# A change to a kernel

A Trainium2 kernel in Tile. Each change is traced through the code before it is run; then its result is given, and at the end why.

## The inputs

From the reference program:

~~~python
D_MODEL = 1024
BATCH = 1
SEQ = 512
DEPTH = 2
EXPAND = 2
MIX_WIDTH = EXPAND * D_MODEL
GMLP_WIDTH = MIX_WIDTH // 2
GMLP_GROUPS = 4
GMLP_GROUP_DIM = GMLP_WIDTH // GMLP_GROUPS
GMLP_CHUNK = 128
ATTN_WIDTH = MIX_WIDTH // 2
HEAD_DIM = 128
N_Q_HEADS = ATTN_WIDTH // HEAD_DIM
N_KV_HEADS = 2
GQA_GROUP = N_Q_HEADS // N_KV_HEADS
KV_WIDTH = N_KV_HEADS * HEAD_DIM
WINDOW = 128
ATTN_BLOCK = 128
HGRN_WIDTH = MIX_WIDTH
HGRN_HEAD_DIM = 128
HGRN_HEADS = HGRN_WIDTH // HGRN_HEAD_DIM
HGRN_CHUNK = 64
EPS = 1e-6
N_EVEN = (DEPTH + 1) // 2
N_ODD = DEPTH // 2
EVEN_SPLITS = [GMLP_WIDTH, GMLP_WIDTH, GMLP_WIDTH, ATTN_WIDTH, KV_WIDTH, KV_WIDTH, ATTN_WIDTH]
ODD_SPLITS = [HGRN_WIDTH] * 5
IN_EVEN = sum(EVEN_SPLITS)
IN_ODD = sum(ODD_SPLITS)
kernel_name = "hybrid_gmlp_swa_hgrn2_encoder"
F32 = jnp.float32
_first_inputs = setup_inputs
_narrow_inputs = setup_inputs
~~~

The reference program's inputs, by name, type and shape:

~~~text
x: float32 [1, 512, 1024]
norm_g_even: float32 [1, 1024]
w_in_even: float32 [1, 1024, 5632]
gmlp_ln_g: float32 [1, 1024]
gmlp_ln_b: float32 [1, 1024]
gmlp_w_s: float32 [1, 4, 128, 128]
gmlp_b_s: float32 [1, 4, 128]
attn_sink: float32 [1, 8]
w_out_even: float32 [1, 2048, 1024]
norm_g_odd: float32 [1, 1024]
w_in_odd: float32 [1, 1024, 10240]
hgrn_gamma_fwd: float32 [2, 2048]
hgrn_gamma_bwd: float32 [2, 2048]
hgrn_head_norm_g: float32 [1, 2048]
w_out_odd: float32 [1, 2048, 1024]
final_norm_g: float32 [1024]
~~~

## The kernel

This version passes the check below.

~~~python
from collections import deque
from contextlib import ExitStack
import concourse.bass as bass
import concourse.tile as tile
from concourse import mybir
from concourse.bass import ts
from concourse.masks import make_identity
from concourse._compat import with_exitstack
F32 = mybir.dt.float32
F32R = mybir.dt.float32r
BF16 = mybir.dt.bfloat16
I32 = mybir.dt.int32
AF = mybir.ActivationFunctionType
ALU = mybir.AluOpType
AX = mybir.AxisListType
P = 128
S = 512
NT = 4
D = 1024
KT = 8
EPS = 1e-6
HEADS = 16
NQ = 8
SCALE = 128 ** -0.5
FAR = 1e30
SLOT = 8
class Weights:
    def __init__(self, tc, pool, dma_ahead, split_ahead, raw_bufs, bufs):
        self.tc, self.nc, self.pool = tc, tc.nc, pool
        self.dma_ahead, self.split_ahead = dma_ahead, split_ahead
        self.raw_bufs, self.bufs = raw_bufs, bufs
        self.src, self.raw, self.ready = [], {}, {}
        self.n_dma = self.n_split = self.n_used = 0
    def add(self, ap):
        self.src.append(ap)
    def _dma(self):
        ap = self.src[self.n_dma]
        t = self.pool.tile(list(ap.shape), F32, tag="wraw", name="wraw", bufs=self.raw_bufs)
        self.nc.sync.dma_start(out=t, in_=ap)
        self.raw[self.n_dma] = t
        self.n_dma += 1
    def _split(self):
        i = self.n_split
        raw = self.raw.pop(i)
        hi = self.pool.tile(list(raw.shape), F32R, tag="whi", name="whi", bufs=self.bufs)
        lo = self.pool.tile(list(raw.shape), F32R, tag="wlo", name="wlo", bufs=self.bufs)
        self.nc.scalar.copy(hi, raw)
        self.nc.vector.tensor_tensor(out=lo, in0=raw, in1=hi.bitcast(F32), op=ALU.subtract)
        self.ready[i] = (hi, lo)
        self.n_split += 1
    def ahead(self, extra=0):
        n = len(self.src)
        while self.n_dma < min(n, self.n_used + self.dma_ahead + extra):
            self._dma()
        while self.n_split < min(n, self.n_used + self.split_ahead + extra):
            self._split()
    def take(self):
        self.n_used += 1
        self.ahead()
        return self.ready.pop(self.n_used - 1)
@with_exitstack
def tile_encoder(ctx, tc, x, nge, wie, lng, lnb, ws, bs, sink, woe, ngo, wio, gaf, gab, hng, woo, fng, out):
    nc = tc.nc
    x = x[0]
    out = out[0]
    wie, woe, wio, woo = wie[0], woe[0], wio[0], woo[0]
    cp = ctx.enter_context(tc.tile_pool(name="const", bufs=1))
    wp = ctx.enter_context(tc.tile_pool(name="weights", bufs=1))
    act = ctx.enter_context(tc.tile_pool(name="acts", bufs=1))
    pm = ctx.enter_context(tc.tile_pool(name="pm", bufs=4, space=bass.MemoryType.PSUM))
    pq = ctx.enter_context(tc.tile_pool(name="pq", bufs=4, space=bass.MemoryType.PSUM))
    def mm_bank():
        return pm.tile([P, 512], F32, tag="mm", name="mm")
    def sm_bank():
        return pq.tile([P, 512], F32, tag="sm", name="sm")
    W = Weights(tc, wp, dma_ahead=7, split_ahead=3, raw_bufs=4, bufs=4)
    OU, OV, OZA, OQ, OKV, OZB = 0, 1024, 2048, 3072, 4096, 4608
    def cols(w, c0, n):
        return w[:, c0:c0 + n].rearrange("(k p) n -> p k n", p=P)
    def add_tcols(w, c0):
        W.add(cols(w, c0, P))
    def add_nat(w, c0):
        for j in range(4):
            W.add(cols(w[2 * j * P:(2 * j + 2) * P], c0, 512))
    def add_out(w, k0, nk=4):
        for nh in range(2):
            for j in range(nk // 2):
                r0 = (k0 + 2 * j) * P
                W.add(cols(w[r0:r0 + 2 * P], nh * 512, 512))
    xs = []
    for t in range(NT):
        xt = act.tile([P, D], F32, tag=f"x{t}", name=f"x{t}")
        nc.sync.dma_start(out=xt, in_=x[ts(t, P), :])
        xs.append(xt)
    def bcast_row(pool, row, n, tag):
        t = pool.tile([P, n], F32, tag=tag, name=tag)
        nc.gpsimd.dma_start(out=t, in_=row.partition_broadcast(P))
        return t
    gain = bcast_row(cp, nge[0], D, "gain")
    ident = cp.tile([P, P], F32, tag="ident", name="ident")
    make_identity(nc, ident)
    mhalf = cp.tile([P, 4], F32, tag="mhalf", name="mhalf")
    nc.gpsimd.memset(mhalf, -0.5)
    small = ctx.enter_context(tc.tile_pool(name="small", bufs=4))
    def rstd_of(ss, n, scale, name):
        v = small.tile([P, n], F32, tag=name + "v", name=name + "v")
        nc.vector.tensor_scalar(out=v, in0=ss, scalar1=scale, scalar2=EPS, op0=ALU.mult, op1=ALU.add)
        r = small.tile([P, n], F32, tag=name + "r", name=name + "r")
        nc.gpsimd.tensor_tensor(out=r, in0=v, in1=mhalf[:, :n], op=ALU.pow)
        return r
    hhi = act.tile([P, KT, S], F32R, tag="hhi", name="hhi")
    hlo = act.tile([P, KT, S], F32R, tag="hlo", name="hlo")
    def norm_tile(xt, g, pool, tag="h"):
        h = pool.tile([P, D], F32, tag=tag, name="h", bufs=1)
        ss = small.tile([P, 1], F32, tag="ss", name="ss")
        nc.scalar.activation(h, xt, AF.Square, accum_out=ss)
        r = rstd_of(ss, 1, 1.0 / D, "nr")
        nc.vector.scalar_tensor_tensor(out=h, in0=xt, scalar=r, in1=g, op0=ALU.mult, op1=ALU.mult)
        return h
    def norm_to_hT(t, g, pool):
        h = norm_tile(xs[t], g, pool)
        for kq in range(2):
            ps = sm_bank()
            for j in range(4):
                nc.tensor.transpose(ps[:, ts(j, P)], h[:, ts(4 * kq + j, P)], ident)
            pv = ps.rearrange("p (j t) -> p j t", j=4)
            hv = hhi[:, 4 * kq:4 * kq + 4, ts(t, P)]
            nc.scalar.copy(hv, pv)
            nc.vector.tensor_tensor(out=hlo[:, 4 * kq:4 * kq + 4, ts(t, P)], in0=pv, in1=hv.bitcast(F32), op=ALU.subtract)
    side, waiting = [], deque()
    count = [0]
    def tick():
        while waiting and len(side) < 3:
            side.append([waiting.popleft(), 1])
        for job in list(side):
            job[1] -= 1
            if job[1] <= 0:
                try:
                    job[1] = next(job[0])
                except StopIteration:
                    side.remove(job)
    def spawn(gen, delay=1):
        if len(side) < 3:
            side.append([gen, delay])
        else:
            waiting.append(gen)
    def tick_until(cond):
        while not cond():
            assert side or waiting
            tick()
    def mm3(ps, ops):
        n = len(ops)
        for i, (l, r) in enumerate(ops):
            nc.tensor.matmul(ps, lhsT=l, rhs=r, start=(i == 0), stop=(i == n - 1))
            count[0] += 1
            if count[0] % SLOT == 0:
                tick()
    def t_block():
        whi, wlo = W.take()
        ps = mm_bank()
        ops = []
        for k in range(KT):
            ops += [(whi[:, k], hhi[:, k]), (whi[:, k], hlo[:, k]), (wlo[:, k], hhi[:, k])]
        mm3(ps, ops)
        return ps
    def nat_blocks(evac):
        pieces = [W.take() for _ in range(4)]
        for t in range(NT):
            ps = mm_bank()
            ops = []
            for k in range(KT):
                whi, wlo = pieces[k // 2]
                a, b = hhi[:, k, ts(t, P)], hlo[:, k, ts(t, P)]
                ops += [(a, whi[:, k % 2]), (a, wlo[:, k % 2]), (b, whi[:, k % 2])]
            mm3(ps, ops)
            evac(t, ps)
    def out_blocks(acat, done=None):
        nk = len(acat)
        if done is None:
            order = [(nh, t) for nh in range(2) for t in range(NT)]
        else:
            order = [(nh, t) for t in range(NT) for nh in range(2)]
        pieces = {}
        for nh, t in order:
            if nh not in pieces:
                pieces[nh] = [W.take() for _ in range(nk // 2)]
            ps = mm_bank()
            ops = []
            for k in range(nk):
                ahi, alo = acat[k]
                whi, wlo = pieces[nh][k // 2]
                a, b = ahi[:, ts(t, P)], alo[:, ts(t, P)]
                ops += [(a, whi[:, k % 2]), (a, wlo[:, k % 2]), (b, whi[:, k % 2])]
            mm3(ps, ops)
            xv = xs[t][:, ts(nh, 512)]
            nc.vector.tensor_tensor(out=xv, in0=ps, in1=xv, op=ALU.add)
            if done is not None and nh == 1:
                done(t)
    def split_act(pool, src, bufs):
        ahi = pool.tile([P, S], F32R, tag="ahi", name="ahi", bufs=bufs)
        alo = pool.tile([P, S], F32R, tag="alo", name="alo", bufs=bufs)
        nc.scalar.copy(ahi, src)
        nc.vector.tensor_tensor(out=alo, in0=src, in1=ahi.bitcast(F32), op=ALU.subtract)
        return ahi, alo
    add_nat(wie, OKV)
    add_nat(wie, OV)
    add_nat(wie, OV + 512)
    plan0 = [("head", h) for h in range(6)] + [("out", 8)] + [("head", 6), ("head", 7), ("gate", 0), ("gate", 1), ("out", 12)]
    plan0 += [("gate", c) for c in range(2, 8)] + [("out", 0), ("out", 4)]
    for kind, i in plan0:
        if kind == "head":
            add_tcols(wie, OQ + i * P)
            add_tcols(wie, OZB + i * P)
        elif kind == "gate":
            add_tcols(wie, OZA + i * P)
            add_tcols(wie, OU + i * P)
        else:
            add_out(woe, i)
    HW = 2048
    OQ1, OF1, OB1, OI1, OZ1 = 0, HW, 2 * HW, 3 * HW, 4 * HW
    for J in range(4):
        add_nat(wio, OI1 + J * 512)
        add_nat(wio, OZ1 + J * 512)
        if J:
            add_out(woo, 4 * (J - 1), 2 if J == 3 else 4)
        for h in range(4 * J, 4 * J + 4):
            add_tcols(wio, OQ1 + h * P)
            add_tcols(wio, OF1 + h * P)
            add_tcols(wio, OB1 + h * P)
    for k0 in (10, 12, 14):
        add_out(woo, k0, 2)
    with ExitStack() as c0:
        l0 = c0.enter_context(tc.tile_pool(name="l0", bufs=1, reuse_waits="tile"))
        lngb = bcast_row(l0, lng[0], D, "lngb")
        lnbb = bcast_row(l0, lnb[0], D, "lnbb")
        bsb = bcast_row(l0, bs[0].rearrange("g t -> (g t)"), 512, "bsb")
        sinkb = bcast_row(l0, sink[0], NQ, "sinkb")
        wsn = l0.tile([P, 4, P], F32, tag="wsn", name="wsn")
        nc.gpsimd.dma_start(out=wsn, in_=ws[0].rearrange("g t s -> t g s"))
        dist = l0.tile([P, 384], F32, tag="dist", name="dist")
        nc.gpsimd.iota(dist, pattern=[[1, 384]], base=-128, channel_multiplier=-1,
                       allow_small_or_imprecise_dtypes=True)
        ndist = l0.tile([P, 384], F32, tag="mxd", name="ndist", bufs=2)
        nc.vector.tensor_scalar(out=ndist, in0=dist, scalar1=-1.0, scalar2=None, op0=ALU.mult)
        nc.vector.tensor_tensor(out=dist, in0=dist, in1=ndist, op=ALU.max)
        nc.gpsimd.affine_select(out=dist, in_=dist, pattern=[[1, 384]], compare_op=ALU.is_ge,
                                fill=FAR, base=0, channel_multiplier=-1)
        nc.gpsimd.affine_select(out=dist, in_=dist, pattern=[[-1, 384]], compare_op=ALU.is_ge,
                                fill=FAR, base=256, channel_multiplier=1)
        W.ahead(1)
        for t in range(NT):
            norm_to_hT(t, gain, l0)
        wsT = l0.tile([P, 4, P], F32, tag="wsT", name="wsT")
        def prep_ws():
            ps = sm_bank()
            for g in range(4):
                nc.tensor.transpose(ps[:, ts(g, P)], wsn[:, g], ident)
            nc.scalar.copy(wsT.rearrange("p g t -> p (g t)"), ps)
        kT = l0.tile([P, 2, S], F32, tag="kT", name="kT")
        vn_kv = l0.tile([P, NT, 256], F32, tag="vkv", name="vkv")
        def evac_kv(t, ps):
            kn = l0.tile([P, 256], F32, tag="kn", name="kn", bufs=2)
            nc.scalar.copy(kn, ps[:, :256])
            nc.vector.tensor_copy(vn_kv[:, t], ps[:, 256:])
            pt = sm_bank()
            for j in range(2):
                nc.tensor.transpose(pt[:, ts(j, P)], kn[:, ts(j, P)], ident)
            nc.vector.tensor_copy(kT[:, :, ts(t, P)], pt[:, :256].rearrange("p (j t) -> p j t", j=2))
        nat_blocks(evac_kv)
        prep_ws()
        va = [l0.tile([P, D], F32, tag=f"va{t}", name=f"va{t}") for t in range(NT)]
        st = [l0.tile([P, 2, 6], F32, tag=f"st{t}", name=f"st{t}") for t in range(NT)]
        def evac_va(nh):
            def f(t, ps):
                nc.scalar.copy(va[t][:, ts(nh, 512)], ps)
                nc.vector.bn_stats(out=st[t][:, nh], in_=ps)
                if nh == 1:
                    mv = small.tile([P, 2], F32, tag="mv", name="mv")
                    nc.vector.bn_aggr(out=mv, in_=st[t])
                    r = rstd_of(mv[:, 1:2], 1, 1.0, "ln")
                    nc.vector.tensor_scalar(out=va[t], in0=va[t], scalar1=mv[:, 0:1], scalar2=r,
                                            op0=ALU.subtract, op1=ALU.mult)
                    nc.vector.tensor_tensor(out=va[t], in0=va[t], in1=lngb, op=ALU.mult)
                    nc.gpsimd.tensor_tensor(out=va[t], in0=va[t], in1=lnbb, op=ALU.add)
            return f
        nat_blocks(evac_va(0))
        nat_blocks(evac_va(1))
        acat = {}
        KEYS = {0: (0, 2), 1: (0, 3), 2: (1, 4), 3: (2, 4)}
        def attention(h, qT, zs):
            kv = h // 4
            pr = l0.tile([P, NT, 384], F32, tag="pr", name="pr", bufs=2)
            mx = small.tile([P, NT], F32, tag="mx", name="mx")
            banks = {}
            for n in range(NT):
                k0, k1 = KEYS[n]
                w = (k1 - k0) * P
                c0_ = (k0 - n + 1) * P
                if n in (0, 1, 2):
                    bank = sm_bank()
                    pv = bank[:, :w]
                    if n == 0:
                        banks[0] = bank
                else:
                    pv = banks[0][:, 256:512]
                nc.tensor.matmul(pv, lhsT=qT[:, ts(n, P)], rhs=kT[:, kv, k0 * P:k1 * P], start=True, stop=True)
                sv = pr[:, n, :w]
                nc.vector.scalar_tensor_tensor(out=sv, in0=dist[:, c0_:c0_ + w], scalar=-(2.0 ** -(h + 1)), in1=pv,
                                               op0=ALU.mult, op1=ALU.add)
                nc.vector.tensor_reduce(out=mx[:, n:n + 1], in_=sv, axis=AX.X, op=ALU.max)
            nm = small.tile([P, NT], F32, tag="nm", name="nm")
            nc.vector.tensor_scalar(out=nm, in0=mx, scalar1=sinkb[:, h:h + 1], scalar2=-1.0, op0=ALU.max, op1=ALU.mult)
            se = small.tile([P, NT], F32, tag="se", name="se")
            nc.scalar.activation(se, nm, AF.Exp, bias=sinkb[:, h:h + 1])
            sm = small.tile([P, NT], F32, tag="smx", name="smx")
            for n in range(NT):
                k0, k1 = KEYS[n]
                sv = pr[:, n, :(k1 - k0) * P]
                nc.scalar.activation(sv, sv, AF.Exp, bias=nm[:, n:n + 1], accum_out=sm[:, n:n + 1])
            nc.vector.tensor_tensor(out=sm, in0=sm, in1=se, op=ALU.add)
            rd = small.tile([P, NT], F32, tag="rd", name="rd")
            nc.vector.reciprocal(rd, sm)
            for n in range(NT):
                k0, k1 = KEYS[n]
                sv = pr[:, n, :(k1 - k0) * P]
                nc.vector.tensor_scalar(out=sv, in0=sv, scalar1=rd[:, n:n + 1], scalar2=None, op0=ALU.mult)
            yield 5
            pT = l0.tile([P, NT, 384], F32, tag="pT", name="pT", bufs=1)
            for j in range(NT):
                n0, n1 = KEYS[j]
                ps = sm_bank()
                for n in range(n0, n1):
                    nc.tensor.transpose(ps[:, ts(n - n0, P)], pr[:, n, ts(j - KEYS[n][0], P)], ident)
                w = (n1 - n0) * P
                if j % 2:
                    nc.scalar.copy(pT[:, j, :w], ps[:, :w])
                else:
                    nc.vector.tensor_copy(pT[:, j, :w], ps[:, :w])
                if j == 1:
                    yield 1
            yield 1
            po = sm_bank()
            for j in range(NT):
                n0, n1 = KEYS[j]
                nc.tensor.matmul(po[:, n0 * P:n1 * P], lhsT=vn_kv[:, j, ts(kv, P)], rhs=pT[:, j, :(n1 - n0) * P],
                                 start=(j == 0), stop=(j == NT - 1), skip_group_check=True)
            nc.vector.tensor_tensor(out=zs, in0=po, in1=zs, op=ALU.mult)
            acat[8 + h] = split_act(l0, zs, 6)
        def silu_from(ps, pool, tag, bufs, dt=F32):
            z = pool.tile([P, S], F32, tag=tag, name=tag, bufs=bufs)
            nc.scalar.activation(z, ps, AF.Sigmoid)
            nc.vector.tensor_tensor(out=z, in0=ps, in1=z, op=ALU.mult)
            return z
        def head(h):
            ps = t_block()
            qT = l0.tile([P, S], F32, tag="qT", name="qT", bufs=2)
            nc.scalar.activation(qT, ps, AF.Copy, scale=SCALE)
            ps = t_block()
            zs = silu_from(ps, l0, "zb", 2)
            spawn(attention(h, qT, zs))
        def mixer(c, zs):
            g = c // 2
            ps = sm_bank()
            for n in range(NT):
                nc.tensor.matmul(ps[:, ts(n, P)], lhsT=va[n][:, ts(c, P)], rhs=wsT[:, g], start=True, stop=True)
            mxd = l0.tile([P, NT, P], F32, tag="mxd", name="mxd", bufs=2)
            nc.vector.tensor_tensor(out=mxd, in0=ps.rearrange("p (n t) -> p n t", n=NT),
                                    in1=bsb[:, ts(g, P)].unsqueeze(1).broadcast_to([P, NT, P]), op=ALU.add)
            mv = mxd.rearrange("p n t -> p (n t)")
            nc.gpsimd.tensor_tensor(out=zs, in0=zs, in1=mv, op=ALU.mult)
            acat[c] = split_act(l0, zs, 6)
            yield 1
        def gate(c):
            ps = t_block()
            zs = silu_from(ps, l0, "za", 2)
            ps = t_block()
            nc.vector.tensor_tensor(out=zs, in0=ps, in1=zs, op=ALU.mult)
            spawn(mixer(c, zs))
        gain1 = None
        for kind, i in plan0:
            if kind == "head":
                head(i)
            elif kind == "gate":
                gate(i)
            else:
                tick_until(lambda: all(k in acat for k in range(i, i + 4)))
                done = None
                if i == 4:
                    gain1 = bcast_row(l0, ngo[0], D, "lngb")
                    done = lambda t: norm_to_hT(t, gain1, l0)
                out_blocks([acat[k] for k in range(i, i + 4)], done)
    l1 = ctx.enter_context(tc.tile_pool(name="l1", bufs=1, reuse_waits="tile"))
    rows = l1.tile([80, P], F32, tag="rows", name="rows")
    for d, gsrc in enumerate((gaf, gab)):
        nc.gpsimd.dma_start(out=rows[32 * d:32 * d + 32], in_=gsrc.rearrange("l (h d) -> (l h) d", d=P))
    nc.gpsimd.dma_start(out=rows[64:80], in_=hng[0].rearrange("(h d) -> h d", d=P))
    gm = l1.tile([P, 80], F32, tag="gm", name="gm")
    pt = sm_bank()
    nc.tensor.transpose(pt[:, :80], rows, ident[:80, :80])
    nc.vector.tensor_copy(gm, pt[:, :80])
    hg = gm[:, 64:80]
    gv = gm[:, :64].rearrange("p (d l h) -> p d l h", d=2, l=2)
    mx = l1.tile([P, 2, 1, HEADS], F32, tag="gmx", name="gmx")
    nc.vector.tensor_tensor(out=mx, in0=gv[:, :, 0:1], in1=gv[:, :, 1:2], op=ALU.max)
    nc.vector.tensor_tensor(out=gv, in0=gv, in1=mx.broadcast_to([P, 2, 2, HEADS]), op=ALU.subtract)
    nc.scalar.activation(gm[:, :64], gm[:, :64], AF.Exp)
    nc.vector.tensor_tensor(out=mx, in0=gv[:, :, 0:1], in1=gv[:, :, 1:2], op=ALU.add)
    nc.vector.reciprocal(mx, mx)
    nc.vector.tensor_tensor(out=gv, in0=gv, in1=mx.broadcast_to([P, 2, 2, HEADS]), op=ALU.mult)
    lb = l1.tile([P, 2, 1, HEADS], F32, tag="lb", name="lb")
    oml = l1.tile([P, 2, 1, HEADS], F32, tag="oml", name="oml")
    noml = l1.tile([P, 2, 1, HEADS], F32, tag="noml", name="noml")
    nc.vector.tensor_tensor(out=lb, in0=gv[:, :, 0:1], in1=gv[:, :, 1:2], op=ALU.add)
    nc.vector.tensor_tensor(out=lb, in0=lb, in1=gv[:, :, 0:1], op=ALU.subtract)
    nc.vector.tensor_scalar(out=oml, in0=lb, scalar1=-1.0, scalar2=1.0, op0=ALU.mult, op1=ALU.add)
    nc.vector.tensor_scalar(out=noml, in0=lb, scalar1=1.0, scalar2=-1.0, op0=ALU.mult, op1=ALU.add)
    reset = l1.tile([P, 16, 65], BF16, tag="reset", name="reset")
    nc.gpsimd.memset(reset, 1.0)
    nc.gpsimd.memset(reset[:, :, 0:1], 0.0)
    H = P // 2
    mk = l1.tile([P, P], F32, tag="mk", name="mk")
    mx_ = l1.tile([P, H], F32, tag="mkx", name="mkx")
    nc.gpsimd.memset(mk, 1.0)
    nc.gpsimd.memset(mx_, 1.0)
    for m, w, lo_, sgn, base in ((mk, P, 0, 1, 0), (mk, P, H, -1, H), (mx_, H, 0, -1, 0), (mx_, H, H, 1, 0)):
        v = m[lo_:lo_ + H]
        nc.gpsimd.affine_select(out=v, in_=v, pattern=[[sgn, w]], compare_op=ALU.is_ge, fill=0.0, base=base,
                                channel_multiplier=-sgn)
    mkb = mk.unsqueeze(1).broadcast_to([P, 2, P])
    mxb = mx_.unsqueeze(1).broadcast_to([P, 2, H])
    acat1 = {}
    def hgrn(h, sq, sg, iv, zv):
        hl = h % 4
        hs = ts(hl, P)
        c = l1.tile([P, 2, 8, 65], F32, tag="c", name="c", bufs=2)
        nc.gpsimd.memset(c[:, :, :, 0:1], 0.0)
        for d in range(2):
            nc.scalar.activation(c[:, d, :, 1:65], sg[:, d].rearrange("p (n t) -> p n t", t=64), AF.Ln,
                                 scale=oml[:, d, 0, h:h + 1], bias=lb[:, d, 0, h:h + 1])
        for d in range(2):
            nc.vector.tensor_scalar(out=sg[:, d], in0=sg[:, d], scalar1=noml[:, d, 0, h:h + 1],
                                    scalar2=oml[:, d, 0, h:h + 1], op0=ALU.mult, op1=ALU.add)
        cf = c.rearrange("p d n t -> p (d n t)")
        nc.vector.tensor_tensor_scan(out=cf, data0=reset.rearrange("p n t -> p (n t)"), data1=cf, initial=0.0,
                                     op0=ALU.mult, op1=ALU.add)
        tt = small.tile([P, 2, 8, 1], F32, tag="tt", name="tt", bufs=2)
        nc.vector.tensor_copy(tt, c[:, :, :, 64:65])
        nc.vector.tensor_tensor(out=c[:, :, 0::2], in0=c[:, :, 0::2], in1=tt[:, :, 0::2].broadcast_to([P, 2, 4, 65]),
                                op=ALU.subtract)
        en = l1.tile([P, 2, 8, 65], F32, tag="en", name="en", bufs=1)
        enf = en.rearrange("p d n t -> p (d n t)")
        nc.scalar.activation(enf, cf, AF.Exp, scale=-1.0)
        nc.scalar.activation(cf, cf, AF.Exp)
        tf = tt.rearrange("p d n o -> p (d n o)")
        nc.scalar.activation(tf, tf, AF.Exp)
        v8 = lambda a: a.rearrange("p (n t) -> p n t", t=64)
        qf, qb, kf, kb = sq[:, 0], sq[:, 1], sg[:, 0], sg[:, 1]
        nc.vector.tensor_tensor(out=v8(kf), in0=v8(kf), in1=en[:, 0, :, 1:65], op=ALU.mult)
        nc.gpsimd.tensor_tensor(out=v8(qb), in0=v8(qf), in1=en[:, 1, :, 0:64], op=ALU.mult)
        nc.vector.tensor_tensor(out=v8(kb), in0=v8(kb), in1=c[:, 1, :, 0:64], op=ALU.mult)
        nc.gpsimd.tensor_tensor(out=v8(qf), in0=v8(qf), in1=c[:, 0, :, 1:65], op=ALU.mult)
        yield 7
        ck = lambda ap, n: ap[:, ts(n, P)]
        asum = l1.tile([P, NT, P], F32, tag="asum", name="asum", bufs=1)
        ax = l1.tile([P, NT, H], F32, tag="ax", name="ax", bufs=1)
        for b in range(2):
            ps = sm_bank()
            for j in range(2):
                n = 2 * b + j
                lo_, mid, hi_, o = n * P, n * P + H, n * P + P, 192 * j
                nc.tensor.matmul(ps[:H, o:o + P], lhsT=kf[:, lo_:mid], rhs=qf[:, lo_:hi_], start=True, stop=True)
                nc.tensor.matmul(ps[H:, o:o + P], lhsT=kb[:, mid:hi_], rhs=qb[:, lo_:hi_], start=True, stop=True)
                nc.tensor.matmul(ps[:H, o + P:o + 192], lhsT=kb[:, lo_:mid], rhs=qb[:, lo_:mid], start=True, stop=True)
                nc.tensor.matmul(ps[H:, o + P:o + 192], lhsT=kf[:, mid:hi_], rhs=qf[:, mid:hi_], start=True, stop=True)
            pv = ps[:, :384].rearrange("p (n t) -> p n t", n=2)
            nc.vector.tensor_tensor(out=ax[:, 2 * b:2 * b + 2], in0=pv[:, :, P:], in1=mxb, op=ALU.mult)
            nc.vector.tensor_tensor(out=asum[:, 2 * b:2 * b + 2], in0=pv[:, :, :P], in1=mkb, op=ALU.mult)
        for lo_ in (0, H):
            av = asum[lo_:lo_ + H, :, lo_:lo_ + H]
            nc.gpsimd.tensor_tensor(out=av, in0=av, in1=ax[lo_:lo_ + H], op=ALU.add)
        kn = l1.tile([P, 3, 2, P], F32, tag="kn1", name="kn1", bufs=1)
        for b in range(2):
            nj = 2 if b == 0 else 1
            ps = sm_bank()
            for j in range(nj):
                nc.tensor.transpose(ps[:, ts(2 * j, P)], ck(kf, 2 * b + j), ident)
                nc.tensor.transpose(ps[:, ts(2 * j + 1, P)], ck(kb, 3 - 2 * b - j), ident)
            nc.scalar.copy(kn[:, 2 * b:2 * b + nj].rearrange("p j d t -> p (j d t)"), ps[:, :nj * 256])
        yield 1
        pk = []
        for b in range(2):
            nj = 2 if b == 0 else 1
            ps = sm_bank()
            for j in range(nj):
                for d in range(2):
                    jj = 2 * b + j
                    n = jj if d == 0 else 3 - jj
                    nc.tensor.matmul(ps[:, ts(2 * j + d, P)], lhsT=kn[:, jj, d], rhs=iv[:, n, hs], start=True, stop=True)
            pk += [ps[:, j * 256:(j + 1) * 256].rearrange("p (d v) -> p d v", d=2) for j in range(nj)]
        yield 1
        u = l1.tile([P, 3, 2, P], F32, tag="u", name="u", bufs=1)
        for j in range(3):
            src = pk[j]
            if j:
                src = u[:, j]
                nc.vector.tensor_tensor(out=src, in0=pk[j], in1=u[:, j - 1], op=ALU.add)
            for d in range(2):
                m = 2 * (j if d == 0 else 2 - j)
                nc.vector.tensor_scalar(out=u[:, j, d], in0=src[:, d], scalar1=tt[:, d, m + 1], scalar2=tt[:, d, m + 2],
                                        op0=ALU.mult, op1=ALU.mult)
        po = sm_bank()
        for n in range(NT):
            nc.tensor.matmul(po[:, ts(n, P)], lhsT=asum[:, n], rhs=iv[:, n, hs], start=(n == 0), stop=False,
                             skip_group_check=True)
        yield 1
        for j in range(3):
            nc.tensor.matmul(po[:, ts(j + 1, P)], lhsT=ck(qf, j + 1), rhs=u[:, j, 0], start=False, stop=False,
                             skip_group_check=True)
            nc.tensor.matmul(po[:, ts(2 - j, P)], lhsT=ck(qb, 2 - j), rhs=u[:, j, 1], start=False, stop=(j == 2),
                             skip_group_check=True)
        yield 1
        o2 = l1.tile([P, NT, P], F32, tag="o2", name="o2", bufs=1)
        pov = po.rearrange("p (n v) -> p n v", n=NT)
        nc.scalar.activation(o2.rearrange("p n v -> p (n v)"), po, AF.Square)
        ss = small.tile([P, NT], F32, tag="hss", name="hss")
        nc.vector.tensor_reduce(out=ss, in_=o2, axis=AX.X, op=ALU.add)
        r = rstd_of(ss, NT, 1.0 / P, "hr")
        nc.vector.tensor_tensor(out=o2, in0=pov, in1=r.unsqueeze(2).broadcast_to([P, NT, P]), op=ALU.mult)
        nc.gpsimd.tensor_tensor(out=o2, in0=o2, in1=zv[:, :, hs], op=ALU.mult)
        yield 3
        ps = sm_bank()
        for n in range(NT):
            nc.tensor.transpose(ps[:, ts(n, P)], o2[:, n], ident)
        ahi = l1.tile([P, S], F32R, tag="ahi", name="ahi", bufs=6)
        alo = l1.tile([P, S], F32R, tag="alo", name="alo", bufs=6)
        nc.scalar.activation(ahi, ps, AF.Copy, scale=hg[:, h:h + 1])
        nc.vector.scalar_tensor_tensor(out=alo, in0=ps, scalar=hg[:, h:h + 1], in1=ahi.bitcast(F32),
                                       op0=ALU.mult, op1=ALU.subtract)
        acat1[h] = (ahi, alo)
        yield 1
    for J in range(4):
        iv = l1.tile([P, NT, 512], F32, tag="iv", name="iv", bufs=2)
        zv = l1.tile([P, NT, 512], F32, tag="zv", name="zv", bufs=2)
        def evac_i(t, ps):
            nc.scalar.copy(iv[:, t], ps)
        def evac_z(t, ps):
            nc.scalar.activation(zv[:, t], ps, AF.Sigmoid)
            nc.vector.tensor_tensor(out=zv[:, t], in0=ps, in1=zv[:, t], op=ALU.mult)
        nat_blocks(evac_i)
        nat_blocks(evac_z)
        if J:
            n = 2 if J == 3 else 4
            tick_until(lambda: 4 * (J - 1) + n - 1 in acat1)
            out_blocks([acat1[4 * (J - 1) + k] for k in range(n)])
        for h in range(4 * J, 4 * J + 4):
            sq = l1.tile([P, 2, S], F32, tag="sq", name="sq", bufs=2)
            sg = l1.tile([P, 2, S], F32, tag="sg", name="sg", bufs=2)
            ps = t_block()
            nc.scalar.activation(sq[:, 0], ps, AF.Sigmoid)
            nc.vector.tensor_tensor(out=sq[:, 0], in0=ps, in1=sq[:, 0], op=ALU.mult)
            for d in range(2):
                ps = t_block()
                nc.scalar.activation(sg[:, d], ps, AF.Sigmoid)
            spawn(hgrn(h, sq, sg, iv, zv))
    gain2 = bcast_row(cp, fng, D, "gain")
    def finish(t):
        y = norm_tile(xs[t], gain2, l1, "en")
        nc.sync.dma_start(out=out[ts(t, P), :], in_=y)
    for k0 in (10, 12, 14):
        tick_until(lambda: k0 + 1 in acat1)
        out_blocks([acat1[k0], acat1[k0 + 1]], finish if k0 == 14 else None)
_INS = ['x', 'norm_g_even', 'w_in_even', 'gmlp_ln_g', 'gmlp_ln_b', 'gmlp_w_s', 'gmlp_b_s', 'attn_sink',
        'w_out_even', 'norm_g_odd', 'w_in_odd', 'hgrn_gamma_fwd', 'hgrn_gamma_bwd', 'hgrn_head_norm_g',
        'w_out_odd', 'final_norm_g']
_OUTS = [((1, 512, 1024), 'float32')]
def kernel(**inputs):
    import numpy as _np
    import concourse.bacc as _bacc
    import concourse.tile as _tile
    from concourse import mybir as _mybir
    from concourse.bass_utils import run_bass_kernel_spmd as _run
    nc = _bacc.Bacc("TRN2", target_bir_lowering=False, num_devices=1)
    arrays, args = {}, []
    for name in _INS:
        a = _np.ascontiguousarray(inputs[name])
        arrays[f"in_{name}_dram"] = a
        args.append(nc.dram_tensor(f"in_{name}_dram", a.shape, _mybir.dt.from_np(a.dtype), kind="ExternalInput").ap())
    for i, (shape, dtype) in enumerate(_OUTS):
        dt = _mybir.dt.from_np(_np.dtype(dtype))
        args.append(nc.dram_tensor(f"out_{i}_dram", shape, dt, kind="ExternalOutput").ap())
    with _tile.TileContext(nc) as tc:
        tile_encoder(tc, *args)
    r = _run(nc, [arrays], core_ids=[0])
    got = tuple(r.results[0][f"out_{i}_dram"] for i in range(len(_OUTS)))
    return got[0]
~~~

## The check

Each version is built for the chip and then run in the instruction-level simulator with its race detector on. The run must end, and the outputs must be finite and agree with the reference within bounds. A version can fail by a data race, a semaphore race, a deadlock, NaN or inf, wrong values, a read of memory that it has not written, or a refusal by the build. The simulator fills memory that was never written with NaN and refuses most reads of bytes that still belong to an earlier tile. Tile gives a tile its slot at its first write; tiles of one tag take their slots in the order in which the code first writes them, while other ready work may be reordered; a deadlock over slots is found when the kernel is built.

## Change 1, to the kernel above

~~~diff
--- before.py
+++ after.py
@@ -48,11 +48,17 @@
         self.nc.vector.tensor_tensor(out=lo, in0=raw, in1=hi.bitcast(F32), op=ALU.subtract)
         self.ready[i] = (hi, lo)
         self.n_split += 1
-    def ahead(self, extra=0):
+    def dma(self, n):
+        for _ in range(n):
+            self._dma()
+    def split(self, n):
+        for _ in range(n):
+            self._split()
+    def ahead(self):
         n = len(self.src)
-        while self.n_dma < min(n, self.n_used + self.dma_ahead + extra):
+        while self.n_dma < min(n, self.n_used + self.dma_ahead):
             self._dma()
-        while self.n_split < min(n, self.n_used + self.split_ahead + extra):
+        while self.n_split < min(n, self.n_used + self.split_ahead):
             self._split()
     def take(self):
         self.n_used += 1
@@ -87,39 +93,39 @@
             for j in range(nk // 2):
                 r0 = (k0 + 2 * j) * P
                 W.add(cols(w[r0:r0 + 2 * P], nh * 512, 512))
-    xs = []
-    for t in range(NT):
-        xt = act.tile([P, D], F32, tag=f"x{t}", name=f"x{t}")
-        nc.sync.dma_start(out=xt, in_=x[ts(t, P), :])
-        xs.append(xt)
-    def bcast_row(pool, row, n, tag):
-        t = pool.tile([P, n], F32, tag=tag, name=tag)
-        nc.gpsimd.dma_start(out=t, in_=row.partition_broadcast(P))
-        return t
-    gain = bcast_row(cp, nge[0], D, "gain")
+    xs = [act.tile([P, D], F32, tag=f"x{t}", name=f"x{t}") for t in range(NT)]
+    def load_x(t):
+        nc.sync.dma_start(out=xs[t], in_=x[ts(t, P), :])
+    small = ctx.enter_context(tc.tile_pool(name="small", bufs=4))
     ident = cp.tile([P, P], F32, tag="ident", name="ident")
-    make_identity(nc, ident)
+    ones = cp.tile([1, P], F32, tag="ones", name="ones")
     mhalf = cp.tile([P, 4], F32, tag="mhalf", name="mhalf")
-    nc.gpsimd.memset(mhalf, -0.5)
-    small = ctx.enter_context(tc.tile_pool(name="small", bufs=4))
+    def spread(row, n):
+        ps = sm_bank()
+        nc.tensor.matmul(ps[:, :n], lhsT=ones, rhs=row, start=True, stop=True)
+        return ps[:, :n]
     def rstd_of(ss, n, scale, name):
         v = small.tile([P, n], F32, tag=name + "v", name=name + "v")
         nc.vector.tensor_scalar(out=v, in0=ss, scalar1=scale, scalar2=EPS, op0=ALU.mult, op1=ALU.add)
+        return inv_sqrt(v, n, name)
+    def inv_sqrt(v, n, name):
         r = small.tile([P, n], F32, tag=name + "r", name=name + "r")
         nc.gpsimd.tensor_tensor(out=r, in0=v, in1=mhalf[:, :n], op=ALU.pow)
         return r
     hhi = act.tile([P, KT, S], F32R, tag="hhi", name="hhi")
     hlo = act.tile([P, KT, S], F32R, tag="hlo", name="hlo")
-    def norm_tile(xt, g, pool, tag="h"):
-        h = pool.tile([P, D], F32, tag=tag, name="h", bufs=1)
-        ss = small.tile([P, 1], F32, tag="ss", name="ss")
-        nc.scalar.activation(h, xt, AF.Square, accum_out=ss)
-        r = rstd_of(ss, 1, 1.0 / D, "nr")
-        nc.vector.scalar_tensor_tensor(out=h, in0=xt, scalar=r, in1=g, op0=ALU.mult, op1=ALU.mult)
-        return h
-    def norm_to_hT(t, g, pool):
-        h = norm_tile(xs[t], g, pool)
+    halves = [slice(0, 512), slice(512, 1024)]
+    def square_half(t, nh, ss, scratch):
+        nc.scalar.activation(scratch[:, :512], xs[t][:, halves[nh]], AF.Square, scale=1.0 / 32, accum_out=ss[:, nh:nh + 1])
+    def rstd_halves(ss, name):
+        v = small.tile([P, 1], F32, tag=name + "v", name=name + "v")
+        nc.vector.tensor_scalar(out=v, in0=ss[:, 0:1], scalar1=ss[:, 1:2], scalar2=EPS, op0=ALU.add, op1=ALU.add)
+        return inv_sqrt(v, 1, name)
+    def norm_to_hT(t, g, h, ss):
+        r = rstd_halves(ss, "nr")
         for kq in range(2):
+            cs = halves[kq]
+            nc.vector.scalar_tensor_tensor(out=h[:, cs], in0=xs[t][:, cs], scalar=r, in1=g[kq], op0=ALU.mult, op1=ALU.mult)
             ps = sm_bank()
             for j in range(4):
                 nc.tensor.transpose(ps[:, ts(j, P)], h[:, ts(4 * kq + j, P)], ident)
@@ -194,8 +200,8 @@
             mm3(ps, ops)
             xv = xs[t][:, ts(nh, 512)]
             nc.vector.tensor_tensor(out=xv, in0=ps, in1=xv, op=ALU.add)
-            if done is not None and nh == 1:
-                done(t)
+            if done is not None:
+                done(t, nh)
     def split_act(pool, src, bufs):
         ahi = pool.tile([P, S], F32R, tag="ahi", name="ahi", bufs=bufs)
         alo = pool.tile([P, S], F32R, tag="alo", name="alo", bufs=bufs)
@@ -231,25 +237,56 @@
         add_out(woo, k0, 2)
     with ExitStack() as c0:
         l0 = c0.enter_context(tc.tile_pool(name="l0", bufs=1, reuse_waits="tile"))
-        lngb = bcast_row(l0, lng[0], D, "lngb")
-        lnbb = bcast_row(l0, lnb[0], D, "lnbb")
-        bsb = bcast_row(l0, bs[0].rearrange("g t -> (g t)"), 512, "bsb")
-        sinkb = bcast_row(l0, sink[0], NQ, "sinkb")
-        wsn = l0.tile([P, 4, P], F32, tag="wsn", name="wsn")
-        nc.gpsimd.dma_start(out=wsn, in_=ws[0].rearrange("g t s -> t g s"))
+        def h_tile():
+            return l0.tile([P, D], F32, tag="pr", name="h", bufs=2)
+        load_x(0)
+        nc.gpsimd.memset(ones, 1.0)
+        nc.gpsimd.memset(mhalf, -0.5)
+        make_identity(nc, ident)
+        grow = l0.tile([1, D], F32, tag="mxd", name="grow", bufs=2)
+        nc.scalar.dma_start(out=grow, in_=nge)
+        W.dma(2)
+        load_x(1)
+        W.dma(2)
+        load_x(2)
+        load_x(3)
+        gps = [spread(grow[:, cs], 512) for cs in halves]
+        for t in range(NT):
+            ss = small.tile([P, 2], F32, tag="ss", name="ss")
+            h = h_tile()
+            for nh in range(2):
+                square_half(t, nh, ss, h)
+            norm_to_hT(t, gps, h, ss)
+            if t < 2:
+                W.split(2)
+        rows = l0.tile([1, 2 * D + 512], F32, tag="pT", name="rows")
+        nc.scalar.dma_start(out=rows[:, :D], in_=lng)
+        nc.scalar.dma_start(out=rows[:, D:2 * D], in_=lnb)
+        nc.scalar.dma_start(out=rows[:, 2 * D:], in_=bs.rearrange("o g t -> o (g t)"))
+        srow = l0.tile([1, NQ], F32, tag="srow", name="srow")
+        nc.scalar.dma_start(out=srow, in_=sink)
+        wsn = l0.tile([P, 4, P], F32, tag="mxd", name="wsn", bufs=2)
+        nc.scalar.dma_start(out=wsn, in_=ws[0].rearrange("g t s -> t g s"))
+        lngb = l0.tile([P, D], F32, tag="lngb", name="lngb")
+        lnbb = l0.tile([P, D], F32, tag="lnbb", name="lnbb")
+        bsb = l0.tile([P, 512], F32, tag="bsb", name="bsb")
+        sinkb = l0.tile([P, NQ], F32, tag="sinkb", name="sinkb")
         dist = l0.tile([P, 384], F32, tag="dist", name="dist")
-        nc.gpsimd.iota(dist, pattern=[[1, 384]], base=-128, channel_multiplier=-1,
-                       allow_small_or_imprecise_dtypes=True)
-        ndist = l0.tile([P, 384], F32, tag="mxd", name="ndist", bufs=2)
-        nc.vector.tensor_scalar(out=ndist, in0=dist, scalar1=-1.0, scalar2=None, op0=ALU.mult)
-        nc.vector.tensor_tensor(out=dist, in0=dist, in1=ndist, op=ALU.max)
-        nc.gpsimd.affine_select(out=dist, in_=dist, pattern=[[1, 384]], compare_op=ALU.is_ge,
-                                fill=FAR, base=0, channel_multiplier=-1)
-        nc.gpsimd.affine_select(out=dist, in_=dist, pattern=[[-1, 384]], compare_op=ALU.is_ge,
-                                fill=FAR, base=256, channel_multiplier=1)
-        W.ahead(1)
-        for t in range(NT):
-            norm_to_hT(t, gain, l0)
+        def prep_rows():
+            for nh, cs in enumerate(halves):
+                nc.scalar.copy(lngb[:, cs], spread(rows[:, cs], 512))
+                nc.scalar.copy(lnbb[:, cs], spread(rows[:, D + 512 * nh:D + 512 * nh + 512], 512))
+            nc.scalar.copy(bsb, spread(rows[:, 2 * D:], 512))
+            nc.scalar.copy(sinkb, spread(srow, NQ))
+            nc.gpsimd.iota(dist, pattern=[[1, 384]], base=-128, channel_multiplier=-1,
+                           allow_small_or_imprecise_dtypes=True)
+            ndist = l0.tile([P, 384], F32, tag="mxd", name="ndist", bufs=2)
+            nc.vector.tensor_scalar(out=ndist, in0=dist, scalar1=-1.0, scalar2=None, op0=ALU.mult)
+            nc.vector.tensor_tensor(out=dist, in0=dist, in1=ndist, op=ALU.max)
+            nc.gpsimd.affine_select(out=dist, in_=dist, pattern=[[1, 384]], compare_op=ALU.is_ge,
+                                    fill=FAR, base=0, channel_multiplier=-1)
+            nc.gpsimd.affine_select(out=dist, in_=dist, pattern=[[-1, 384]], compare_op=ALU.is_ge,
+                                    fill=FAR, base=256, channel_multiplier=1)
         wsT = l0.tile([P, 4, P], F32, tag="wsT", name="wsT")
         def prep_ws():
             ps = sm_bank()
@@ -268,6 +305,7 @@
             nc.vector.tensor_copy(kT[:, :, ts(t, P)], pt[:, :256].rearrange("p (j t) -> p j t", j=2))
         nat_blocks(evac_kv)
         prep_ws()
+        prep_rows()
         va = [l0.tile([P, D], F32, tag=f"va{t}", name=f"va{t}") for t in range(NT)]
         st = [l0.tile([P, 2, 6], F32, tag=f"st{t}", name=f"st{t}") for t in range(NT)]
         def evac_va(nh):
@@ -386,8 +424,20 @@
                 tick_until(lambda: all(k in acat for k in range(i, i + 4)))
                 done = None
                 if i == 4:
-                    gain1 = bcast_row(l0, ngo[0], D, "lngb")
-                    done = lambda t: norm_to_hT(t, gain1, l0)
+                    g1row = l0.tile([1, D], F32, tag="pT", name="g1row")
+                    nc.sync.dma_start(out=g1row, in_=ngo)
+                    gain1 = l0.tile([P, D], F32, tag="lngb", name="gain1")
+                    for cs in halves:
+                        nc.scalar.copy(gain1[:, cs], spread(g1row[:, cs], 512))
+                    g1 = [gain1[:, cs] for cs in halves]
+                    sst, ht = {}, {}
+                    def done(t, nh):
+                        if nh == 0:
+                            sst[t] = small.tile([P, 2], F32, tag="ss", name="ss")
+                            ht[t] = h_tile()
+                        square_half(t, nh, sst[t], ht[t])
+                        if nh == 1:
+                            norm_to_hT(t, g1, ht[t], sst[t])
                 out_blocks([acat[k] for k in range(i, i + 4)], done)
     l1 = ctx.enter_context(tc.tile_pool(name="l1", bufs=1, reuse_waits="tile"))
     rows = l1.tile([80, P], F32, tag="rows", name="rows")
@@ -562,10 +612,23 @@
                 ps = t_block()
                 nc.scalar.activation(sg[:, d], ps, AF.Sigmoid)
             spawn(hgrn(h, sq, sg, iv, zv))
-    gain2 = bcast_row(cp, fng, D, "gain")
-    def finish(t):
-        y = norm_tile(xs[t], gain2, l1, "en")
-        nc.sync.dma_start(out=out[ts(t, P), :], in_=y)
+    g2row = l1.tile([1, D], F32, tag="zv", name="g2row", bufs=2)
+    nc.sync.dma_start(out=g2row, in_=fng.unsqueeze(0))
+    gain2 = l1.tile([P, D], F32, tag="iv", name="gain2", bufs=2)
+    for cs in halves:
+        nc.scalar.copy(gain2[:, cs], spread(g2row[:, cs], 512))
+    sst = {}
+    def finish(t, nh):
+        if nh == 0:
+            sst[t] = small.tile([P, 2], F32, tag="ss", name="ss")
+        junk = l1.tile([P, 512], F32, tag="o2", name="junk", bufs=1)
+        square_half(t, nh, sst[t], junk)
+        if nh == 1:
+            r = rstd_halves(sst[t], "nr")
+            for cs in halves:
+                xv = xs[t][:, cs]
+                nc.vector.scalar_tensor_tensor(out=xv, in0=xv, scalar=r, in1=gain2[:, cs], op0=ALU.mult, op1=ALU.mult)
+                nc.sync.dma_start(out=out[ts(t, P), cs], in_=xv)
     for k0 in (10, 12, 14):
         tick_until(lambda: k0 + 1 in acat1)
         out_blocks([acat1[k0], acat1[k0 + 1]], finish if k0 == 14 else None)
~~~

### Trace

1. Hunks in order.
 - `Weights`: adds `dma(n)` and `split(n)`; `ahead` loses `extra`.
 - Top: `load_x`, `ones` [1,128], `spread` (K=1 matmul into an `sm` bank); `bcast_row`, the `gain` tile and `norm_tile` go. Norm becomes `square_half`, `rstd_halves` and a half-wise `norm_to_hT`; `ss` becomes [P,2].
 - `out_blocks`: `done(t, nh)` for both halves.
 - l0 start: `h` under tag `pr`, `grow` and `wsn` under `mxd`, `rows` under `pT`, new `srow`, `gps` in PSUM; `prep_rows` fills `lngb`, `lnbb`, `bsb`, `sinkb`, `dist`.
 - Call `prep_rows()` after `prep_ws()`.
 - Layer-0 end: `g1row` (`pT`), `gain1` (`lngb`), new `done`.
 - End: `g2row` (`zv`), `gain2` (`iv`), `junk` (`o2`), in-place scaling of `xs`, output by halves.

2. Weight counters. Does the explicit start leave them inconsistent? `W.dma(2)` twice gives n_dma=4, filling 4 `wraw` slots. `W.split(2)` at t=0 and t=1 gives n_split=4, filling 4 `whi`/`wlo` slots. First `take`: n_used=1, DMAs to 8, splits to 4, so no split is added and `ready.pop(0)` exists. Second `take`: DMAs to 9, splits to 5. Fourth: DMAs to 11, splits to 7. Raw tile 4 needs only the release by split 0. Split 4 waits for the kv block's last use of piece 0, and the kv evacuation uses neither `whi` nor `wlo`. No cycle.

3. Who writes the new operands before the first read? `ones`, `mhalf` and `ident` are written on GpSimd before `spread` or any transpose. `xs[t]` tiles are created early and written by `load_x` before `square_half`. `grow` is loaded as [1,1024]. `ps[:, :n]` is 128 partitions by at most 512 fp32, one bank, with K=1 on both operands at partition 0: legal. It uses start=True, so stale bits do not matter.

4. Slots while `gps` is alive. `gps` holds two of four `sm` banks until t=3 reads them. `norm_to_hT` writes 8 further banks. Could bank t1k0 wait for `gps[0]`, whose last reader is t=3, while t=3's `h` waits for t=1? A fixed ring would lock: gps in 0,1, t0 in 2,3, t1k0 in 0. Tile allocates from a pool of free slots, however, so t1k0 takes the bank t0k0 freed after its ACT copy and DVE subtract. Those readers need nothing from later tiles. Closed by free-slot allocation, together with the two banks left over.

5. DVE operands: `scalar_tensor_tensor(out=h[:, cs], in0=xs[t][:, cs], scalar=r, in1=g[kq])` has one PSUM tensor input; the Trainium skill's PSUM page forbids two. `gps` banks have no later writer while read, and the transposes land in other banks.

6. Norm arithmetic. Square with scale 1/32 sums x²/1024 per half. `rstd_halves` adds column 0, column 1 and EPS, then takes power -0.5. Both columns are written: nh=0 and nh=1. The scratch `h[:, :512]` is written twice by ACT, then each half is overwritten by DVE before its own transposes: kq=0 reads columns 0-511, kq=1 reads 512-1023. Tracked by Tile.

7. Tag `mxd`, two slots of 4 KiB: `grow`, `wsn`, `ndist`, then the mixers' tiles. `ndist` needs `grow` freed, which happens after the two spreads. The first mixer tile needs `wsn` freed, after `prep_ws`. No circularity.
 Tag `pT`: `rows` is [1,2560], freed by `prep_rows`, then attention, then `g1row`. Tag `pr`: four `h`, then eight heads, then four `ht`; ("out",12) already required heads 4 to 7, so all `pr` readers are emitted before `ht`.

8. Are the moved broadcasts read early? `lngb` and `lnbb` are first read in `evac_va(1)`; `sinkb` and, outside `prep_rows` itself, `dist` in `attention`; `bsb` in `mixer`. All follow `prep_rows()`, which comes after the kv block and `prep_ws()`. `rows` is rebound in l1 later, but `prep_rows` ran before. `sst` is rebound only after the last layer-0 `done`.

9. Space. l0: `pT` 6 to 10 KiB (+4), `mxd` +2 KiB on each of 2 slots (+4), tag `h` -4, `wsn` -2, `srow` tiny. `const`: `gain` -4, `ones` +0.5. Net about -1.5 KiB. l1: `gain2` and `g2row` are 4 KiB in 8 KiB slots, `junk` 2 KiB in a 2 KiB slot. No growth.

10. Layer-0 end. `out 4` is last, and order is t then nh, so `done(0,0)`, `done(0,1)`, … to `done(3,1)`; each square follows the residual add of its own half. `gain1` reuses `lngb`'s slot, whose last reader was the LayerNorm multiply.

11. The end of layer 1: could `g2row` wait for a `zv` reader emitted after it? That reader would need later `sm` banks, first written in order behind the spread, a deadlock. `zv` J=2 is read by heads 8 to 11. A head runs its segments at ticks 1, 8, 9, 10, 11, 12, 15 and 16 after spawning. Spawns come 72/8 = 9 ticks apart, and three run at once, so no queue builds up. After head 11, J=3's two `nat_blocks` run 192 matmuls, 24 ticks, more than 16. Heads 8 to 11 are therefore fully emitted before heads 12 to 15. `g2row` and `gain2` take J=2's slots; heads 14 and 15 still use J=3's. Closed by the tick count.

12. `sm` there: head 14 may hold two `pk` banks when the two spreads are emitted; each spread frees its bank after one copy, and the `u` steps need no new bank. No cycle.

13. `finish`: `tick_until` for 15 precedes it, so `o2` has no remaining hgrn user. The scaling of both halves follows both squares; each output DMA reads the half just scaled, and the four t values times two halves cover 512x1024.

14. DMA shapes: `nge`, `lng`, `lnb`, `sink` and `ngo` are [1,n]; `bs` becomes [1,512]; `fng.unsqueeze(0)` is [1,1024]. All are same-dtype, legal for the HWDGE queues.

15. Forecast: no fault found. The riskiest access is the long-held `gps` pair in PSUM, closed by free-slot allocation with two banks to spare; next is `g2row` in the `zv` tag, closed by 24 ticks against 16.

Verdict before the run: it passes the check (chance of passing: 86 in 100).

### Result

The version passed the check.

## Why change 1 passed

A near version deadlocked:

~~~text
DeadlockException: Deadlock detected!
Tile en_7592 (needed by I-7593, InstActivation from kernel.py::502) is waiting for a slot of tag 'en' (without tag= or offset=, a tile's tag is its name) of pool 'l1' (bufs=1); all of that tag's slots are held by gain2_7546.
Tile mm_7892 (needed by I-7893, InstMatmult from kernel.py::160) is waiting for a slot of tag 'mm' (without tag= or offset=, a tile's tag is its name) of pool 'pm' (bufs=4); all of that tag's slots are held by mm_7834, mm_7845, mm_7863, mm_7874.
If the tiles on a line above must be live at the same time, raise bufs= for their tag or give some of them another tag.
  line 654, in kernel: with _tile.TileContext(nc) as tc:
~~~

From that version to this one:

~~~diff
--- before.py
+++ after.py
@@ -613,7 +613,7 @@
                 nc.scalar.activation(sg[:, d], ps, AF.Sigmoid)
             spawn(hgrn(h, sq, sg, iv, zv))
-    g2row = l1.tile([1, D], F32, tag="rows2", name="g2row")
+    g2row = l1.tile([1, D], F32, tag="zv", name="g2row", bufs=2)
     nc.sync.dma_start(out=g2row, in_=fng.unsqueeze(0))
-    gain2 = l1.tile([P, D], F32, tag="en", name="gain2")
+    gain2 = l1.tile([P, D], F32, tag="iv", name="gain2", bufs=2)
     for cs in halves:
         nc.scalar.copy(gain2[:, cs], spread(g2row[:, cs], 512))
~~~

The place most likely to break is the tail. `spawn(hgrn(h, sq, sg, iv, zv))` for head 15 only queues a generator. Its first segment, which writes `en`, is emitted at the next tick, inside the `out_blocks` matmuls that follow the `gain2` copies.

In the near version `gain2` sat under tag `en`, with one slot. The message says `en_7592` waits and `gain2_7546` holds the slot. `gain2` is last read in `finish`, in the k0 = 14 block, which needs `acat1[15]`, and that needs head 15's `en`: a cycle. The full `mm` banks are likely its backlog.

Now `gain2` is under `iv` and `g2row` under `zv`, two slots each, with no later first write in either tag. They take the J=2 slots. Heads 8 to 11 are fully emitted by then: head 11 ends 16 ticks after its spawn, and J=3's two `nat_blocks` give 192/8 = 24. Heads 14 and 15 read only J=3's tiles.

The kernel before the change also used `en` in `finish`, but wrote it after `tick_until` had emitted head 15.

The rule comes from the check's text and the message: same-tag tiles get slots in written order, and, where no other slot of the tag can come free, a holder must not need the waiter.

On a chip. No chip run of this version is shown, and a pass in the simulator leaves that open.

The trace in hindsight. Step 11 decided the tail: the run ticks 1, 8, 9, 10, 11, 12, 15, 16, the spacing 72/8 = 9 and 24 against 16 all recount. Step 12's count for head 14, two `pk` banks beside two spreads, also holds.

Step 11 tested only a reader of an older tile. It did not name the sharper point that head 15's whole generator is emitted after `gain2`; its closing, that heads 14 and 15 use J=3's tiles, covers it.

Step 3's "written on GpSimd" rests for `ident` on the unprinted body of `make_identity`. The pass settles the doubts of steps 4 and 7 about slots in the build, and step 9's space.

To carry over. When a long-lived tile is placed under a borrowed tag beside delayed generators, list the tiles of that tag which the pending generators have yet to write, and check that none must be written before the borrower's last read, unless another slot of the tag can come free for it.
